# A change to a kernel

A Trainium2 kernel in raw Bass. Each change is traced through the code before it is run; then its result is given, and at the end why.

## The inputs

From the reference program:

~~~python
D_MODEL = 1024
BATCH = 1
SEQ = 256
DEPTH = 2
CHUNK = 64
HEAD_DIM = 64
N_SELF_HEADS = 12
N_DIFF_HEADS = 6
N_MEM_HEADS = 4
N_MEM = 256
SELF_WIDTH = N_SELF_HEADS * HEAD_DIM
MEM_WIDTH = N_MEM_HEADS * HEAD_DIM
IN_WIDTH = 3 * SELF_WIDTH + MEM_WIDTH
LEFT_CHUNKS = 8
BAND = (LEFT_CHUNKS + 1) * CHUNK
REL_CLIP = 128
N_REL = 2 * REL_CLIP + 1
Q_BLOCK = 128
D_FF = 2816
ROPE_THETA = 10000.0
EPS = 1e-6
NEG_INF = -1e30
N_MIXERS = 2
N_A_LAYERS = (DEPTH + 1) // 2
N_B_LAYERS = DEPTH // 2
DEPTH_2 = 1
N_MIXERS_2 = 3
N_LAYERS_A = len(range(0, DEPTH_2, N_MIXERS_2))
N_LAYERS_B = len(range(1, DEPTH_2, N_MIXERS_2))
N_LAYERS_C = len(range(2, DEPTH_2, N_MIXERS_2))
DEEPNORM_ALPHA = (2.0 * DEPTH_2) ** 0.25
DEEPNORM_BETA = (8.0 * DEPTH_2) ** -0.25
LN_EPS = 1e-5
A_HEADS = 8
A_HEAD_DIM = D_MODEL // A_HEADS
MOBA_BLOCK = 256
MOBA_TOPK = 3
MOBA_Q_CHUNK = 16
REL_BUCKETS = 32
REL_MAX_DIST = 128
B_GROUPS = 8
B_WIDTH = 2 * D_MODEL
B_CHUNK = 128
C_HEADS = 4
C_CHUNK = 64
def setup_inputs(seed=0):
    out = dict(first_inputs(seed))
    for name, value in second_inputs(seed + 1).items():
        if name != "x":
            out[name + "_2"] = value
    return out
def setup_inputs(seed=0):
    import zlib
    import numpy as np
    out = dict(_drawn_inputs(seed))
    spreads = {}
    factors = {'mem_norm': 6.696,
     'mem_q_norm': 8.0,
     'mem_k_norm': 8.0,
     'a_q_norm': 4.641,
     'a_k_norm': 6.18,
     'b_q_norm': 2.953,
     'b_k_norm': 2.827,
     'b_lambda_k1': 2.8,
     'b_lambda_k2': 2.752,
     'b_subln': 3.146,
     'moe_b_router_2': 2.833,
     'moe_b_gate_up_2': 8.0,
     'moe_b_down_2': 8.0}
    for name, (base, spread) in spreads.items():
        noise = np.random.default_rng([zlib.crc32(name.encode()), seed]).standard_normal(out[name].shape)
        drawn = base * np.exp(spread * noise) if base else spread * noise
        out[name] = __import__('jax').numpy.asarray(drawn.astype(out[name].dtype))
    for name, factor in factors.items():
        out[name] = (out[name] * factor).astype(out[name].dtype)
    return out
~~~

## The kernel

This version passes the check below. Parts that the changes do not touch are left out, as marked.

~~~python
from contextlib import ExitStack
import math
import numpy as np
import concourse.bass as bass
from concourse import mybir
F32 = mybir.dt.float32
F32R = mybir.dt.float32r
BF16 = mybir.dt.bfloat16
I32 = mybir.dt.int32
ALU = mybir.AluOpType
ACT = mybir.ActivationFunctionType
AX = mybir.AxisListType
P = 128
D = 1024
KT = D // P
TB = 2
S = TB * P
# ... lines 18 to 38 left out
CH = 2048
RAW = 6
CUT = 3
# ... lines 42 to 52 left out
ROUNDS = S // SLOTS
# ... lines 54 to 70 left out
def build(nc, a, out):
    with ExitStack() as ctx:
        sem = lambda name: ctx.enter_context(nc.semaphore(name))
        def sb(name, shape, dt=F32, stack=ctx):
            return stack.enter_context(nc.sbuf_tensor("sb_" + name, shape, dt))
        raw = sb("raw", [P, RAW, CH])
        cuts = ExitStack()
        w_hi = sb("w_hi", [P, CUT, CH], F32R, cuts)
        w_lo = sb("w_lo", [P, CUT, CH], F32R, cuts)
        cuts.close()
        w_free = sb("w_free", [P, 2 * CUT, CH])
        x = sb("x", [P, TB, D])
        nat_more = sb("nat_more", [P, 2, CH])
        nat, more_raw = nat_more[:, 0, :].rearrange("p (b d) -> p b d", b=TB), nat_more[:, 1, :]
        ident = sb("ident", [P, P])
        gcol = sb("gcol", [P, 80])
        grow = sb("grow", [P, P])
# ... lines 88 to 95 left out
        wr = sb("wr", [P, KT, N_E], stack=router_rows)
# ... lines 97 to 130 left out
        pickT = sb("pickT", [P, S], F32R, late)
        gate = sb("gate", [P, TB, EV], stack=late)
        place = sb("place", [P, TB, EV], stack=late)
        lgT = sb("lgT", [2 * N_E, S], stack=late)
# ... lines 135 to 144 left out
        centred_T = sb("centred_T", [P, TB, KT, P], stack=router_turned)
        router_turned.close()
        turned_rows = ExitStack()
        xT_hi = sb("xT_hi", [P, KT, S], F32R, turned_rows)
        xT_lo = sb("xT_lo", [P, KT, S], F32R, turned_rows)
# ... lines 150 to 155 left out
        row_scale = sb("row_scale", [P, S], stack=ffn)
# ... lines 157 to 159 left out
        qkT = sb("qkT", [P, 16, S], stack=att)
        kvm = sb("kvm", [P, TB, 512], stack=att)
        prob = sb("prob", [P, 2, 4, S], stack=att)
# ... lines 163 to 167 left out
        kept_0 = sb("kept_0", [P, CH], stack=moe)
        ln0_gain = sb("ln0_gain", [P, D], stack=first_gain)
        first_gain.close()
        xs_even = sb("xs_even", [P, KT, 2, SLOTS], stack=moe)
        kept_1 = sb("kept_1", [P, CH], stack=moe)
        ln0_bias = sb("ln0_bias", [P, D], stack=first_bias)
        first_bias.close()
        xs_odd = sb("xs_odd", [P, KT, 2, SLOTS], stack=moe)
        late_raw = sb("late_raw", [P, 2, CH], stack=moe)
        kept_more = sb("kept_more", [P, 2, CH], stack=moe)
# ... lines 178 to 188 left out
        slots = [t.rearrange("p a n -> p (a n)") for t in (
            raw[:, 0:2, :], raw[:, 2:4, :], late_raw[:], nat_more[:], raw[:, 4:6, :], w_free[:, 0:2, :], w_free[:, 2:4, :],
# ... lines 191 to 194 left out
        ps = ctx.enter_context(nc.psum_tensor("ps", [P, 8, 512], F32))
        qk_flat = qkT[:].rearrange("p a b -> p (a b)")
        rel_rows = probT[:].rearrange("p a b c -> p (a b c)")
        strip = more_raw.rearrange("p (h w) -> p h w", h=8)
        strip_b = nat[:, 0, :].rearrange("p (h w) -> p h w", h=4)
        mem = prob[:].rearrange("p a b c -> p (a b c)").rearrange("p (b d) -> p b d", b=TB)
        ext = nc.dram_tensor("ext", (3, 12, 512), F32)
# ... lines 202 to 207 stand in the diff
        up_limited = sem("up_limited")
        flip_loaded = sem("flip_loaded")
        bias_loaded, bias_step, bias_made = sem("bias_loaded"), sem("bias_step"), sem("bias_made")
        gcol_turned, qscale_made = sem("gcol_turned"), sem("qscale_made")
# ... lines 212 to 216 left out
        spread, row_scale_made, gate_scaled = sem("spread"), sem("row_scale_made"), sem("gate_scaled")
# ... lines 218 to 279 left out
        strip_parts = [w[:, (c_out(0) + 2) % CUT, :].rearrange("p (h w) -> p h w", h=8) for w in (w_hi, w_lo)]
# ... lines 281 to 324 left out
        def _(sp):
            def load_chunk(c, src, laps=0, shape=None):
                if not isinstance(laps, int) or c + LAP * laps >= RAW:
                    sp.wait_ge(lo_made, LAP * laps + (c - RAW + 1))
                dst = raw[:, c % RAW, :].rearrange("p (a n) -> p a n", a=shape)
                sp.dma_start(dst, src).then_inc(raw_loaded[c % RAW], 16)
            def ffn_chunks(c0, wg, wu, wd):
                gsrc = lambda w, j: w.rearrange("(k p) f -> p k f", p=P)[:, :, bass.ds(j * 256, 256)]
                dsrc = lambda j: wd.rearrange("(j k p) n -> j p k n", p=P, k=2)[j]
# ... lines 334 to 344 stand in the diff
                        c = c0 + 2 + 3 * jj
                        load_chunk(c, gsrc(wg, j), it, shape=KT)
                        load_chunk(c + 1, gsrc(wu, j), it, shape=KT)
                        load_chunk(c + 2, dsl(j - 1), it, shape=2)
# ... lines 349 to 354 left out
                load_chunk(c0 + FFN_C - 1, dsl(FFN_PAIRS - 1), shape=2)
            def product_chunks(c0, w, order):
                for n, col in enumerate(order):
                    for h in range(2):
                        src = w[h * 512:(h + 1) * 512, col * 512:(col + 1) * 512].rearrange("(k p) n -> p k n", p=P)
                        load_chunk(c0 + 2 * n + h, src, shape=4)
# ... lines 361 to 370 left out
            sp.dma_start(ident[:], a["c_ident"]).then_inc(ident_loaded, 16)
# ... lines 372 to 385 left out
            for i in range(2):
                ffn_chunks(c_ffn1(i), a["ffn1_w_gate"][i], a["ffn1_w_up"][i], a["ffn1_w_down"][i])
                if i == 0:
                    sp.wait_ge(bias_made, 1)
                    sp.dma_start(qk_flat[:, 0:4 * S], a["c_rel"]).then_inc(rel_loaded, 16)
# ... lines 391 to 405 left out
            sp.dma_start(qk_flat[0:32, 0:2 * S], a["c_t5"]).then_inc(rel_loaded, 16)
# ... lines 407 to 438 left out
            def step_loads(e, s, laps=0, first=0):
                if first == 0:
# ... lines 441 to 444 left out
                for j in range(max(1, first), 4):
# ... lines 446 to 450 left out
            for j in range(2):
                sp.wait_ge(lo_made, MOE_C0 - RAW + 2 * j + 2)
# ... lines 453 to 463 left out
            sp.wait_ge(lo_made, MOE_C0)
# ... lines 465 to 472 left out
            step_loads(0, 0, first=2)
# ... lines 474 to 503 left out
        def _(pool):
# ... lines 505 to 508 left out
            for t in range(2):
# ... lines 510 to 515 left out
                for r in range(3):
                    if r:
                        pool.tensor_tensor(src, src, part, ALU.subtract).then_inc(bias_step, 1)
# ... lines 519 to 523 left out
                    last = pool.tensor_copy(bias_parts[32 * r:32 * r + 32, t * D:(t + 1) * D],
                                            part[32 * r:32 * r + 32, :])
                    if t < 1 or r < 2:
                        last.then_inc(bias_step, 1)
                        n += 1
                        pool.wait_ge(bias_step, n)
            last.then_inc(bias_made, 1)
# ... lines 531 to 542 left out
            pool.wait_ge(gcol_turned, 2)
            pool.tensor_scalar(grow[:], ident[:], ALPHA, None, ALU.mult).then_inc(scale_made, 1)
# ... lines 545 to 547 left out
        def _(sc):
            def cut(c, laps=0):
                sc.wait_ge(raw_loaded[c % RAW], 16 * (c // RAW + 1) + 16 * laps)
                if c >= CUT:
                    sc.wait_ge(chunk_used, c + 1 + LAP * laps - CUT)
                sc.activation(w_hi[:, c % CUT, :], raw[:, c % RAW, :], ACT.Copy).then_inc(hi_made, 1)
            def warm(func):
                sc.activation(stat[:, 12:13], stat[:, 14:15], func)
            def norm(n, t, src, ready=None):
# ... lines 557 to 559 left out
                for b in range(TB):
                    if ready:
                        sc.wait_ge(*ready[b])
# ... lines 563 to 567 left out
            def row_sums(n, b, ready):
                sc.wait_ge(*ready)
# ... lines 570 to 573 left out
            def both_sums(f, ready):
                i, which = f // 2, (T_FFN1, T_FFN2)[f % 2]
                sc.wait_ge(turned, 4 * t_of(i, which))
                for b in range(TB):
                    row_sums(n_of(i, which), b, ready[b])
            def turn(t, gain=None, base=0, part=range(4)):
                for q in part:
                    sc.wait_ge(turned, 4 * t + q + 1)
                    if gain is None:
                        sc.activation(xT_hi[:, 2 * q:2 * q + 2, :].rearrange("p a b -> p (a b)"), ps[:, q, :],
                                      ACT.Copy).then_inc(turn_hi, 1)
                    else:
                        for k in (2 * q, 2 * q + 1):
                            ins = sc.activation(xT_hi[:, k, :], ps[:, base + q, (k % 2) * S:(k % 2 + 1) * S],
                                                ACT.Identity, scale=gcol[:, gain + k:gain + k + 1])
                        ins.then_inc(turn_hi, 1)
            def ffn_step(g, c, slot, laps=0):
# ... lines 591 to 593 left out
                sc.activation(a_hi[:, slot, :], act[:, slot, :], ACT.Copy).then_inc(act_hi, 1)
            def ffn_phase(f, c0, ready, others=(), last=None):
                cut(c0 + AHEAD)
                both_sums(f, ready)
                cut(c0 + 1 + AHEAD)
                sc.wait_ge(spread, f + 1)
                sc.activation(row_scale[:], ps[:, 7, 0:S], ACT.Copy).then_inc(row_scale_made, 1)
                ffn_step(FFN_PAIRS * f, c0, 0)
                def two_steps(it):
                    for jj in range(2):
                        c = c0 + 2 + 3 * jj
                        cut(c + AHEAD, it)
                        cut(c + 1 + AHEAD, it)
                        ffn_step(2 * it + (FFN_PAIRS * f + 1 + jj), c, 1 - jj, it)
                        cut(c + 2 + AHEAD, it)
                for it, other in enumerate(others):
                    two_steps(it)
                    other()
                with sc.Fori(len(others), (FFN_PAIRS - 1) // 2) as it:
                    two_steps(it)
                cut(c0 + FFN_C - 1 + AHEAD)
                if last:
                    last()
            def project(g0, c0, order, dst, during=None, heads_of=None, before_second=None, before_read=None):
                for n, col in enumerate(order):
# ... lines 619 to 621 left out
                    if ahead and not late:
                        cut(c + AHEAD)
                    if n and heads_of is not None:
                        head_roots(heads_of, n)
                    if late:
                        cut(c + AHEAD)
                    if before_second:
                        before_second(n)
                    if ahead:
                        cut(c + 1 + AHEAD)
# ... lines 632 to 639 left out
                    ins = sc.activation(dst[:, :, 512 * col:512 * (col + 1)], ps[:, bank:bank + 2, :], ACT.Copy)
# ... lines 641 to 644 left out
            def tile_copies(w, kind, tiles, pairs_before):
                for m, tile in enumerate(tiles):
                    t = tile % 8
                    sc.wait_ge(qk_turned, 8 * w + pairs_before + m // 2 + 1)
                    src = ps[:, t // 2, (t % 2) * S:(t % 2 + 1) * S]
                    if is_key(kind, tile):
                        ins = sc.activation(qkT[:, tile, :], src, ACT.Copy)
# ... lines 652 to 655 left out
                    else:
                        ins = sc.activation(qkT[:, tile, :], src, ACT.Copy, scale=HD ** -0.5)
                    ins.then_inc(tiles_copied, 1)
            def moba_keys():
                for t in range(8):
                    sc.wait_ge(qk_turned, 8 * 2 + 4 + t // 2 + 1)
                    sc.activation(qkT[:, 8 + t, :], ps[:, t // 2, (t % 2) * S:(t % 2 + 1) * S],
                                  ACT.Copy).then_inc(k_copied, 1)
# ... lines 664 to 666 left out
            def attend(u0, groups, later_tiles=None, ending=None):
                turned_out = not groups[-1]["diff"]
                def exps(n):
                    g, u, p = groups[n], u0 + n, (u0 + n) % 2
                    sc.wait_ge(max_made, u + 1)
                    for h in range(4):
                        src = ps[:, 2 * p + h % 2, (h // 2) * S:(h // 2) * S + g["nk"] * P]
# ... lines 674 to 676 left out
                def output_parts(n):
# ... lines 678 to 680 left out
                    sc.activation(turned_outputs(xT_hi, u, g), src, ACT.Copy).then_inc(o_hi, 1)
# ... lines 682 to 694 left out
                def strip_part(h):
                    sc.activation(strip_parts[0][:, h:h + 4, :], strip[:, h:h + 4, :], ACT.Copy).then_inc(strip_hi, 1)
                def remainder():
# ... lines 698 to 703 left out
                    for n in range(len(groups)):
# ... lines 705 to 709 left out
                        sc.activation(probT[:].rearrange("p a b c -> p (a b c)")[:, 0:m],
                                      ps[:, 4:6, :].rearrange("p a b -> p (a b)")[:, 0:m],
                                      ACT.Copy).then_inc(probT_made, 1)
# ... lines 713 to 731 left out
            def first_layer_norm():
                warm(ACT.Sqrt)
                for b in range(TB):
                    sc.wait_ge(ln_var, b + 1)
                    sc.activation(stat[:, 4 + b:5 + b], stat[:, 2 + b:3 + b], ACT.Sqrt).then_inc(ln_std, 1)
                    for h in range(2):
                        sc.wait_ge(rows_turned, 2 * b + h + 1)
                        sc.activation(centred_T[:, b, 4 * h:4 * h + 4, :].rearrange("p k t -> p (k t)"), ps[:, 2 * b + h, :],
                                      ACT.Copy).then_inc(rows_copied, 1)
                sc.wait_ge(ln_std, TB)
                warm(ACT.Exp)
            def last_layer_norm(more):
# ... lines 744 to 749 left out
                sc.activation(stat[:, 9:10], stat[:, 8:9], ACT.Copy, scale=-1.0 / D).then_inc(last_mean, 1)
# ... lines 751 to 767 left out
            def memory_norm(i):
                sc.wait_ge(mem_loaded, 16 * (i + 1))
                sc.wait_ge(qscale_made, 5)
                norm(n_of(i, T_MEM), t_of(i, T_MEM), mem)
                if i == 0:
                    sc.wait_ge(flip_loaded, 16)
                    sc.activation(flip_r[:], flip[:], ACT.Copy).then_inc(flip_cut, 1)
            gain_rows = [a[name].rearrange("i (k p) -> (i k) p", p=P) for name in ("ffn1_norm", "mem_norm", "mix_norm", "ffn2_norm")]
            sc.dma_start(grow[0:16, :], gain_rows[0]).then_inc(first_gains_loaded, 16)
            for n in range(1, 4):
                sc.dma_start(grow[16 * n:16 * n + 16, :], gain_rows[n]).then_inc(rows_loaded, 16)
            for r, name, n in ((64, "mem_q_norm", 2), (66, "mem_k_norm", 2), (68, "a_q_norm", 1), (69, "a_k_norm", 1)):
                sc.dma_start(grow[r:r + n, :].rearrange("i (h d) -> i h d", h=2),
                             bass.AP(a[name].tensor, a[name].offset, [[HD, n], [0, 2], [1, HD]])).then_inc(rows_loaded, 16)
            sc.dma_start(grow[70:78, :], a["ln_b_2"][0, 0].rearrange("(k p) -> k p", p=P)).then_inc(rows_loaded, 16)
            sc.wait_ge(eps_made, 2)
            for i in range(2):
                kind = ("rel", "diff")[i]
                rows = lambda n: [(x_updated, n + b) for b in range(TB)]
                warm(ACT.Sqrt)
                if i == 0:
# ... lines 789 to 800 stand in the diff
                norm(n_of(i, T_MIX), t_of(i, T_MIX), x, rows(4 * i + 1))
                cut(c_in(i))
                cut(c_in(i) + 1)
                turn(t_of(i, T_MIX), gain0[T_MIX] + 8 * i, 2, range(2))
                sc.wait_ge(chunk_used, c_kv(i) + 2)
                sc.activation(kvm[:], ps[:, 0:2, :], ACT.Copy).then_inc(proj_read, 1)
# ... lines 807 to 826 left out
                ffn_phase(2 * i + 1, c_ffn2(i), ((out_added, i + 1), (proj_read, g_out(i) + 2)), (lambda_exps, nothing, nothing, sines) if i == 0 else ())
# ... lines 828 to 836 left out
            def read_gate(t, laps):
                sc.wait_ge(chunk_used, used_no(t, laps))
                sc.activation(gate_part, ps[:, 0, :], ACT.Copy).then_inc(gate_read, 1)
            def gate_rows(e, bank=3):
                sc.wait_ge(folded, 2 * e + 1)
                sc.activation(m_sig, ps[:, bank, :], ACT.Sigmoid, scale=SWIGLU_ALPHA).then_inc(m_sig_made, 1)
                sc.activation(m_g, ps[:, bank, :], ACT.Copy).then_inc(m_g_made, 1)
            def turned_picks(e, par):
                sc.wait_ge(pickT_turned, e + 1)
                sc.activation(pickT[:], ps[:, 3, 0:S], ACT.Copy)
                sc.activation(slot_gate[:, par:par + 1], ps[:, 3, S:S + 1], ACT.Copy).then_inc(pickT_made, 1)
# ... lines 848 to 871 left out
            def first_round():
                for s in range(LOOP_S[0]):
                    step(0, s, 0)
                    if s == BIAS_STEP:
                        sc.wait_ge(gates_turned, 1)
                        sc.activation(lgT[0:N_E, :], ps[0:N_E, 3, 0:S], ACT.Copy).then_inc(gates_copied, 1)
# ... lines 878 to 902 left out
        def _(ve):
            def cut(c, laps=0):
                ve.wait_ge(hi_made, c + 1 + LAP * laps)
                ve.tensor_tensor(w_lo[:, c % CUT, :], raw[:, c % RAW, :], w_hi[:, c % CUT, :].bitcast(F32),
                                 ALU.subtract).then_inc(lo_made, 1)
            def cut_half(c, h):
                cols = slice(h * CH // 2, (h + 1) * CH // 2)
                ve.wait_ge(hi_made, c + 1)
                ins = ve.tensor_tensor(w_lo[:, c % CUT, cols], raw[:, c % RAW, cols], w_hi[:, c % CUT, cols].bitcast(F32),
                                       ALU.subtract)
                if h:
                    ins.then_inc(lo_made, 1)
# ... lines 915 to 924 left out
            def turn(t, gain=None, base=0, part=range(4)):
                for q in part:
                    ve.wait_ge(turn_hi, 4 * t + q + 1)
                    hi = xT_hi[:, 2 * q:2 * q + 2, :].bitcast(F32)
                    if gain is None:
                        ve.tensor_tensor(xT_lo[:, 2 * q:2 * q + 2, :].rearrange("p a b -> p (a b)"), ps[:, q, :],
                                         hi.rearrange("p a b -> p (a b)"), ALU.subtract).then_inc(turn_lo, 1)
                    else:
                        for k in (2 * q, 2 * q + 1):
                            ins = ve.scalar_tensor_tensor(
                                out=xT_lo[:, k, :], in0=ps[:, base + q, (k % 2) * S:(k % 2 + 1) * S],
                                scalar=gcol[:, gain + k:gain + k + 1], in1=xT_hi[:, k, :].bitcast(F32),
                                op0=ALU.mult, op1=ALU.subtract)
                        ins.then_inc(turn_lo, 1)
            def ffn_step(g, c, slot, laps=0):
                by_block = lambda t: t.rearrange("p (f s) -> p f s", f=2)
                over = row_scale[:].unsqueeze(1).to_broadcast([P, 2, S])
# ... lines 942 to 947 left out
                ve.tensor_tensor(by_block(own), by_block(own), over, ALU.mult).then_inc(gated_made, 1)
                ve.wait_ge(gated_made, 2 * g + 2)
                ve.wait_ge(chunk_used, c + 2 + LAP * laps)
                ve.tensor_tensor(act[:, slot, :], ps[:, 2 * slot + 1, :], gated[:, slot, :], ALU.mult).then_inc(act_made, 1)
# ... lines 952 to 961 stand in the diff
                    for jj in range(2):
                        c = c0 + 2 + 3 * jj
                        cut(c + AHEAD, it)
                        cut(c + 1 + AHEAD, it)
                        ffn_step(2 * it + (FFN_PAIRS * f + 1 + jj), c, 1 - jj, it)
                        cut(c + 2 + AHEAD, it)
                for it, other in enumerate(others):
                    two_steps(it)
                    other()
                with ve.Fori(len(others), (FFN_PAIRS - 1) // 2) as it:
                    two_steps(it)
                if last:
                    cut(c0 + FFN_C - 1 + AHEAD)
                    last()
                else:
                    cut_half(c0 + FFN_C - 1 + AHEAD, 0)
                ve.wait_ge(down_half, 2 * f + 1)
                ve.scalar_tensor_tensor(out=x[:, 0, :], in0=ps[:, 4:6, :].rearrange("p a b -> p (a b)"), scalar=0.5,
                                        in1=x[:, 0, :], op0=ALU.mult, op1=ALU.add).then_inc(x_updated, 1)
                for h in range(2):
                    if h and first_tile:
                        first_tile()
                    ve.wait_ge(*((down_half, 2 * f + 2), (chunk_used, c0 + FFN_C))[h])
                    cols = x[:, 1, 512 * h:512 * (h + 1)]
                    ve.scalar_tensor_tensor(out=cols, in0=ps[:, 6 + h, :], scalar=0.5, in1=cols, op0=ALU.mult,
                                            op1=ALU.add).then_inc((x_half, x_updated)[h], 1)
            def project(g0, c0, n_groups, add=None, heads_of=None, stats=None, before_heads=None, before_second=None,
                        after_cuts=None, outs_before=0, bank0=4, first_tile=None):
                for n in range(n_groups):
# ... lines 991 to 993 left out
                    if ahead and not late:
                        cut(c + AHEAD)
# ... lines 996 to 999 left out
                    if late:
                        cut(c + AHEAD)
                    if before_second:
                        before_second(n)
                    if first_tile and n == n_groups - 1:
                        cut_half(c + 1 + AHEAD, 0)
                    elif ahead:
                        cut(c + 1 + AHEAD)
# ... lines 1008 to 1012 left out
                    if n == n_groups - 1:
                        for b in range(TB):
                            if b and first_tile:
                                first_tile()
# ... lines 1017 to 1036 left out
            def head_norms(i, n):
# ... lines 1038 to 1069 left out
                if i == 1 and n > 1:
# ... lines 1071 to 1085 left out
                    step(ve.tensor_tensor(both[:, :, :, h0], both[:, :, :, h0], crossed[:, :, :, h1], ALU.subtract))
# ... lines 1087 to 1089 left out
            def moba_queries():
                for t in range(8):
                    ve.wait_ge(qk_turned, 8 * 2 + t // 2 + 1)
                    ve.tensor_scalar(qkT[:, t, :], ps[:, t // 2, (t % 2) * S:(t % 2 + 1) * S], P ** -0.5, None,
                                     ALU.mult).then_inc(q_copied, 1)
            def attend(u0, groups):
# ... lines 1096 to 1103 left out
                def follow(n):
# ... lines 1105 to 1114 left out
                    if g["diff"]:
# ... lines 1116 to 1124 left out
                        for h in range(2):
                            ve.scalar_tensor_tensor(out=prob[:, p, 2 * h, keys], in0=prob[:, p, 2 * h, keys],
                                                    scalar=soft[:, p, 8 + 2 * h:9 + 2 * h], in1=prob[:, p, 2 * h + 1, keys],
                                                    op0=ALU.mult, op1=ALU.subtract).then_inc(mixed, 1)
                def outputs(n):
                    g, u, p = groups[n], u0 + n, (u0 + n) % 2
                    k, dv = g["n"], g["dv"]
                    if turned_out:
                        ve.wait_ge(o_hi, s0 + n + 1)
                        src = ps[:, 6 + p, 0:k * dv].rearrange("p (t q) -> p t q", q=P)
                        ve.tensor_tensor(turned_outputs(xT_lo, u, g), src, turned_outputs(xT_hi, u, g).bitcast(F32),
                                         ALU.subtract).then_inc(o_made, 1)
# ... lines 1137 to 1151 left out
                def strip_rest(h):
                    ve.wait_ge(strip_hi, h // 4 + 1)
                    ve.tensor_tensor(strip_parts[1][:, h:h + 4, :], strip[:, h:h + 4, :],
                                     strip_parts[0][:, h:h + 4, :].bitcast(F32), ALU.subtract).then_inc(strip_lo, 1)
# ... lines 1156 to 1183 left out
            def first_layer_norm(b):
# ... lines 1185 to 1189 left out
                def centre(b):
                    ve.wait_ge(moe_loaded, MOE_LOADS)
                    for h in range(2):
                        cols = slice(512 * h, 512 * (h + 1))
                        ve.scalar_tensor_tensor(out=x[:, b, cols], in0=x[:, b, cols], scalar=mean_var[:, b, 0:1],
                                                in1=ln0_gain[:, cols], op0=ALU.subtract, op1=ALU.mult).then_inc(centred, 1)
# ... lines 1196 to 1206 left out
            def last_layer_norm(more):
# ... lines 1208 to 1220 left out
                ve.scalar_tensor_tensor(out=x[:, 0, :], in0=rows(0), scalar=mean_var[:, 0, 0:1], in1=ln1_gain,
                                        op0=ALU.subtract, op1=ALU.mult).then_inc(ln_step, 1)
# ... lines 1223 to 1233 left out
                    ve.scalar_tensor_tensor(out=x[:, 1, cols], in0=x[:, 1, cols], scalar=stat[:, 7:8], in1=ln1_bias[:, cols],
                                            op0=ALU.mult, op1=ALU.add).then_inc(ln_rows, 1)
            ve.wait_ge(gcol_turned, 1)
            ve.tensor_copy(gcol[:, 0:16], ps[:, 6, 0:16]).then_inc(qscale_made, 1)
# ... lines 1238 to 1244 stand in the diff
                                            in1=gcol[:, k:k + 1], op0=ALU.mult, op1=ALU.mult).then_inc(qscale_made, 1)
                ve.wait_ge(qscale_made, 5)
            def lambdas():
                ve.wait_ge(small_loaded, 16 * 9)
# ... lines 1249 to 1258 left out
            def turns():
                ve.wait_ge(lam_exp, 1)
                ve.tensor_tensor(lam[:, 4:5], lam[:, 2:3], lam[:, 3:4], ALU.subtract).then_inc(lam_step, 1)
# ... lines 1262 to 1291 left out
                        ve.tensor_tensor(turn_by[:, t, b].rearrange("p w (h d) -> p (w h) d", h=2),
                                         bc[:, 4 * HD:6 * HD].rearrange("p (h d) -> p h d", h=4),
                                         trig[:, b, t, :].unsqueeze(1).to_broadcast([P, 4, 32]), ALU.mult).then_inc(trig_gains, 1)
            def nothing():
                pass
# ... lines 1297 to 1318 stand in the diff
                if i == 0:
                    ve.wait_ge(ext_turned, 1)
                    ve.tensor_copy(ang[:, 0, 0:24], ps[:, 7, 0:24]).then_inc(ext_made, 1)
                cut(c_in(i) + 1)
# ... lines 1323 to 1337 left out
                project(g_out(i), c_out(i), 2, add=1.0, outs_before=i, bank0=4 * i, first_tile=lambda: turn(*own, range(1)))
# ... lines 1339 to 1342 left out
                ffn_phase(2 * i + 1, c_ffn2(i), (lambdas, turns, reduced, tables) if i == 0 else (),
                          first_tile=lambda: turn(*after, range(1)))
# ... lines 1345 to 1350 left out
            ve.memset(row_by_distance(8)[:, S:512], NEG).then_inc(ext_copied, 1)
# ... lines 1352 to 1388 left out
            for b in range(TB):
                ve.tensor_scalar(share[:, b, :], lg[:, b, :], top8[:, b, 0:1], None, ALU.subtract).then_inc(shifted, 1)
# ... lines 1391 to 1417 left out
            def outputs(e, par, bank=2):
                ve.wait_ge(y_hi_made, e + 1)
                ve.scalar_tensor_tensor(out=y_lo[:], in0=ps[:, bank, :],
                                        scalar=slot_gate[:, par:par + 1], in1=y_hi[:].bitcast(F32),
                                        op0=ALU.mult, op1=ALU.subtract).then_inc(y_lo_made, 1)
# ... lines 1423 to 1513 left out
        def _(pe):
# ... lines 1515 to 1518 left out
            def keep_busy(n, bank, wide=True):
                for _ in range(n):
                    if wide:
                        pe.matmul(ps[:, bank, :], flip_bf[0:96, :], bias_parts[:, 0:512], start=True, stop=True)
                    else:
                        pe.matmul(ps[:, bank, 0:P], ident[:], ident[:], start=True, stop=True)
            def turn_block(src, b, tiles, base=0, signal=False):
                for q in tiles:
                    for k in (2 * q, 2 * q + 1):
                        o = (k % 2) * S + b * P
                        ins = pe.transpose(ps[:, base + q, o:o + P], src[:, b, k * P:(k + 1) * P], ident[:])
                    if signal:
                        ins.then_inc(turned, 1)
            def turn(src, ready, blocks=range(TB), last=TB - 1, base=0):
                for m, b in enumerate(blocks):
                    pe.wait_ge(*ready[m])
                    turn_block(src, b, range(4), base, b == last)
# ... lines 1536 to 1543 left out
            def rows_of(ready, count):
                return [(ready, count), (ready, count + 1)]
            def spread_scales(f):
                pe.wait_ge(rstd_made, TB * n_of(f // 2, (T_FFN1, T_FFN2)[f % 2]) + TB)
                for b in range(TB):
                    ins = pe.matmul(ps[:, 7, b * P:(b + 1) * P], stat[:, 6 + b:7 + b].to_broadcast([P, P]), ident[:],
# ... lines 1550 to 1554 left out
            def ffn_in(c, bank, laps=0):
                pe.wait_ge(lo_made, c + 1 + LAP * laps)
                s = c % CUT
                for f in range(2):
                    for k in range(KT):
                        w = slice(k * 256 + f * P, k * 256 + (f + 1) * P)
                        ins = three(ps[:, bank, f * S:(f + 1) * S], w_hi[:, s, w], w_lo[:, s, w],
# ... lines 1562 to 1575 stand in the diff
                        l_hi, l_lo = w_hi[:, s, w], w_lo[:, s, w]
                        pe.matmul(o, l_hi, xT_hi[:, k, :], start=k == 0 and f == 0, stop=False, skip_group_check=True)
                        pe.matmul(o, l_hi, xT_lo[:, k, :], start=False, stop=False, skip_group_check=True)
                        ins = pe.matmul(o, l_lo, xT_hi[:, k, :], start=False, stop=k == KT - 1, skip_group_check=True)
                ins.then_inc(chunk_used, 1)
            def ffn_out(c, slot, g, first=False, last=False, laps=0, x_ahead=None):
                pe.wait_ge(act_lo, g + 1)
                pe.wait_ge(lo_made, c + 1 + LAP * laps)
                s = c % CUT
                def rows(b, k, h):
                    l = slice(k * S + b * P, k * S + (b + 1) * P)
                    w = slice(k * D + h * 512, k * D + (h + 1) * 512)
                    return three(ps[:, 4 + 2 * b + h, :], a_hi[:, slot, l], a_lo[:, slot, l],
                                 w_hi[:, s, w], w_lo[:, s, w], first and k == 0, last and k == 1)
                if not last:
# ... lines 1591 to 1602 left out
                if x_ahead:
                    x_ahead()
                rows(1, 0, 1)
                rows(1, 1, 1).then_inc(chunk_used, 1)
# ... lines 1607 to 1613 stand in the diff
                        pe.wait_ge(act_made, g - 1)
# ... lines 1615 to 1620 stand in the diff
                    for jj in range(2):
                        step(1 - jj, c0 + 2 + 3 * jj, it, False, 2 * it + (g0 + 1 + jj))
                pe.wait_ge(act_made, g0 + FFN_PAIRS)
                if ahead:
                    ahead()
                ffn_out(c0 + FFN_C - 1, 0, g0 + FFN_PAIRS - 1, last=True, x_ahead=x_ahead)
            def out_rows(g0, c0, n, h, b, ks=range(4)):
                g, c = g0 + n, c0 + 2 * n + h
                pe.wait_ge(lo_made, c + 1)
                s = c % CUT
                for k in ks:
# ... lines 1632 to 1634 left out
                    ins = three(ps[:, 2 * (g % 2) + b, :], xT_hi[:, kk, l], xT_lo[:, kk, l], w_hi[:, s, w], w_lo[:, s, w],
                                kk == 0, kk == KT - 1)
                return ins
            def project_out(g0, c0, u0, n_groups, done, x_ahead=None):
                pe.wait_ge(o_made, u0 + done[1])
# ... lines 1640 to 1653 left out
            def project(g0, c0, n_groups, t, between=None, bank0=4, half=False, x_ahead=None, rest=None):
                for n in range(n_groups):
# ... lines 1656 to 1658 left out
                    for h in range(2):
                        c = c0 + 2 * n + h
                        pe.wait_ge(lo_made, c + 1)
                        s = c % CUT
                        for b in range(TB):
                            for k in range(4):
# ... lines 1665 to 1671 left out
                                ins = three(ps[:, bank0 + 2 * (g % 2) + b, :], xT_hi[:, kk, l], xT_lo[:, kk, l],
                                            w_hi[:, s, w], w_lo[:, s, w], kk == 0, kk == KT - 1)
# ... lines 1674 to 1680 left out
            def turn_tiles(kind, tiles):
                v = pr_view(kind)
                for tile in tiles:
                    t = tile % 8
                    for b in range(TB):
# ... lines 1686 to 1692 left out
                        o = (t % 2) * S + b * P
                        ins = pe.transpose(ps[:, t // 2, o:o + P], src, ident[:])
                    if t % 2:
                        ins.then_inc(qk_turned, 1)
            def attend(u0, groups, kind, w):
                turned_out, s0 = not groups[-1]["diff"], 8 if u0 == u_moba else 0
                def scores(n):
# ... lines 1700 to 1714 left out
                    at = lambda h: ps[:, 2 * p + h % 2, (h // 2) * S:(h // 2) * S + nk]
# ... lines 1716 to 1735 left out
                def values(n):
# ... lines 1737 to 1745 left out
                    for h in range(g["n"]):
                        row = 2 * h if g["diff"] else h
                        for k in range(g["nk"]):
                            col = (h * g["nk"] + k) * P
                            ins = pe.transpose(ps[:, 4 + col // 512, col % 512:col % 512 + P],
                                               prob[:, p, row, k * P:(k + 1) * P], ident[:])
# ... lines 1752 to 1781 left out
                last = g_in(w) + 5 if w < 2 else g_moba + 6
# ... lines 1783 to 1787 left out
                def first_rows_out(b, ks=range(4)):
                    g, c, done = (g_moba_out, c_moba_out, (1, 3)) if w == 2 else (g_out(w), c_out(w), (4, 6))
                    pe.wait_ge(proj_read, g)
                    pe.wait_ge(o_made, u0 + done[1 - b])
# ... lines 1792 to 1794 left out
                def remainder(later_tiles=None, first_block=None):
                    for n in range(len(groups)):
                        if n == 0:
                            pe.wait_ge(proj_read, last - 1)
# ... lines 1799 to 1801 left out
                        if n == 0:
                            if later_tiles:
                                later_tiles()
                            pe.wait_ge(proj_read, last)
# ... lines 1806 to 1820 left out
                        first_rows_out(0)
                    if g_last_diff:
                        first_block()
                return opening, remainder
# ... lines 1825 to 1837 stand in the diff
                def mix_rows(n, h):
                    if h == 1:
                        return
                    if i == 0:
# ... lines 1842 to 1845 left out
                        for k in range(2):
                            ins = pe.transpose(ps[:, 7, 12 * k:12 * k + 12], rel_rows[0:12, 1 + k * P:1 + (k + 1) * P],
                                               ident[0:12, 0:12])
# ... lines 1849 to 1882 left out
                else:
                    remainder(later_tiles, lambda: turn(nat, [(sub_normed, 1)], (1,), last=0))
                    pe.wait_ge(o_made, u_layer(1) + 8)
                    turn(nat, [(sub_normed, 2)], (0,), last=0)
                    project(g_out(i), c_out(i), 2, t_of(i, T_O), half=True, x_ahead=x_ahead)
                ffn_phase(2 * i + 1, c_ffn2(i), t_of(i, T_FFN2),
# ... lines 1889 to 1915 left out
            def residual(b, h):
                pe.wait_ge(scale_made, 1)
                pe.wait_ge(rows_normed, 2 * h + b + 1)
                pe.matmul(ps[:, 4 + 2 * b + h, :], grow[:], x[:, b, h * 512:(h + 1) * 512], start=True, stop=True)
            def turn_centred(b):
                for h in range(2):
                    pe.wait_ge(centred, 2 * b + h + 1)
                    for k in range(4):
                        kk = 4 * h + k
                        ins = pe.transpose(ps[:, 2 * b + h, k * P:(k + 1) * P], x[:, b, kk * P:(kk + 1) * P], ident[:])
                    ins.then_inc(rows_turned, 1)
            def logits(b):
                for k in range(KT):
                    if k % 4 == 0:
                        pe.wait_ge(rows_copied, 2 * b + k // 4 + 1)
                    ins = pe.matmul(ps[:, 0, b * N_E:(b + 1) * N_E], centred_T[:, b, k, :], wr[:, k, :],
                                    start=k == 0, stop=k == KT - 1)
# ... lines 1933 to 1936 left out
            for k in range(KT):
                ins = pe.matmul(ps[:, 7, 0:N_E], gcol[:, 70 + k:71 + k].to_broadcast([P, P]), wr[:, k, :], start=k == 0,
                                stop=k == KT - 1)
# ... lines 1940 to 1962 left out
            def scatter(last=None):
                for y in (y_hi, y_lo):
                    if last is not None:
                        pe.wait_ge((y_lo_made, y_hi_made)[y is y_hi], last)
                    for b in range(TB):
                        for h in range(2):
                            ins = pe.matmul(ps[:, 4 + 2 * b + h, :], pickT[halves[h], b * P:(b + 1) * P], y[halves[h], :],
                                            start=False, stop=False, skip_group_check=True)
                            if last is not None and y is y_lo:
# ... lines 1972 to 1977 left out
            def gate_up_rows(left, t, j, laps, r):
                pe.wait_ge(slot_loaded[t % RING], loaded_no(t, laps, r))
                for k in range(2):
                    for bank in range(2):
                        for h in range(2):
                            w = slots[t % RING][:, k * CH + bank * D + h * 512:k * CH + bank * D + (h + 1) * 512]
# ... lines 1984 to 2007 left out
            def turn_rows(part, bank):
                by_row = part.rearrange("q (p k) -> q k p", k=4)
                for i in range(4):
                    ins = pe.transpose(ps[:, bank, P * i:P * (i + 1)], by_row[:, i, :], ident[:])
                ins.then_inc(folded, 1)
            def turn_picks(base4, s):
                pe.wait_ge(quad_gates_made, base4 + s // 4 + 1)
                for b in range(TB):
                    own = pick[:, (s // 2) % 2, b, SLOTS * (s % 2):SLOTS * (s % 2 + 1)]
                    for half in halves:
                        pe.matmul(ps[half, 3, b * P:(b + 1) * P], own, ident[:], start=True, stop=True)
                for half in halves:
                    for b in range(TB):
                        own = pick[:, (s // 2) % 2, b, SLOTS * (s % 2):SLOTS * (s % 2 + 1)]
                        ins = pe.matmul(ps[half, 3, S:S + 1], own, quad_gate[:, b, s % 4:s % 4 + 1],
# ... lines 2023 to 2197 left out
~~~

## The check

Each version is built for the chip and then run in the instruction-level simulator with its race detector on. The run must end, and the outputs must be finite and agree with the reference within bounds. A version can fail by a data race, a semaphore race, a deadlock, NaN or inf, wrong values, a read of memory that it has not written, or a refusal by the build. The simulator fills memory that was never written with NaN and refuses most reads of bytes that still belong to an earlier tile.

## Change 1, to the kernel above

~~~diff
--- before.py
+++ after.py
@@ -202,6 +202,7 @@
         raw_loaded = [sem(f"raw_loaded{i}") for i in range(RAW)]
         hi_made, lo_made, chunk_used = sem("hi_made"), sem("lo_made"), sem("chunk_used")
         first_hi, first_lo = sem("first_hi"), sem("first_lo")
+        next_quarter, second_half = sem("next_quarter"), sem("second_half")
         x_loaded, ident_loaded, rows_loaded = [sem(f"x_loaded{b}") for b in range(TB)], sem("ident_loaded"), sem("rows_loaded")
         first_gains_loaded, first_loaded = sem("first_gains_loaded"), sem("first_loaded")
         small_loaded = sem("small_loaded")
@@ -334,11 +335,15 @@
                 dsl = lambda j: wd[bass.ds(j * 256, 256), :].rearrange("(k p) n -> p k n", p=P)
                 if c0 == 0:
                     first = raw[:, 0, :].rearrange("p (a n) -> p a n", a=KT)
-                    sp.dma_start(first[:, 0:4, :], gsrc(wg, 0)[:, 0:4, :]).then_inc(first_loaded, 16)
+                    sp.dma_start(first[:, 0:2, :], gsrc(wg, 0)[:, 0:2, :]).then_inc(first_loaded, 16)
+                    sp.dma_start(first[:, 2:4, :], gsrc(wg, 0)[:, 2:4, :]).then_inc(next_quarter, 16)
                     sp.dma_start(first[:, 4:8, :], gsrc(wg, 0)[:, 4:8, :]).then_inc(raw_loaded[0], 16)
+                    second = raw[:, 1, :].rearrange("p (a n) -> p a n", a=KT)
+                    sp.dma_start(second[:, 0:4, :], gsrc(wu, 0)[:, 0:4, :]).then_inc(second_half, 16)
+                    sp.dma_start(second[:, 4:8, :], gsrc(wu, 0)[:, 4:8, :]).then_inc(raw_loaded[1], 16)
                 else:
                     load_chunk(c0, gsrc(wg, 0), shape=KT)
-                load_chunk(c0 + 1, gsrc(wu, 0), shape=KT)
+                    load_chunk(c0 + 1, gsrc(wu, 0), shape=KT)
                 def two_steps(it):
                     for jj in range(2):
                         j = 1 + jj + 2 * it
@@ -789,12 +794,17 @@
                     sc.wait_ge(qscale_made, 1)
                     turn(0, gain0[T_FFN1], 0, range(1))
                     sc.wait_ge(first_loaded, 16)
-                    sc.activation(w_hi[:, 0, 0:CH // 2], raw[:, 0, 0:CH // 2], ACT.Copy).then_inc(first_hi, 1)
+                    sc.activation(w_hi[:, 0, 0:CH // 4], raw[:, 0, 0:CH // 4], ACT.Copy).then_inc(first_hi, 1)
+                    sc.wait_ge(next_quarter, 16)
+                    sc.activation(w_hi[:, 0, CH // 4:CH // 2], raw[:, 0, CH // 4:CH // 2], ACT.Copy).then_inc(first_hi, 1)
                     turn(0, gain0[T_FFN1], 0, range(1, 2))
                     sc.wait_ge(raw_loaded[0], 16)
                     sc.activation(w_hi[:, 0, CH // 2:CH], raw[:, 0, CH // 2:CH], ACT.Copy).then_inc(hi_made, 1)
                     turn(0, gain0[T_FFN1], 0, range(2, 4))
-                    cut(1)
+                    sc.wait_ge(second_half, 16)
+                    sc.activation(w_hi[:, 1, 0:CH // 2], raw[:, 1, 0:CH // 2], ACT.Copy).then_inc(first_hi, 1)
+                    sc.wait_ge(raw_loaded[1], 16)
+                    sc.activation(w_hi[:, 1, CH // 2:CH], raw[:, 1, CH // 2:CH], ACT.Copy).then_inc(hi_made, 1)
                 else:
                     turn(t_of(i, T_FFN1), gain0[T_FFN1] + 8 * i)
                 ffn_phase(2 * i, c_ffn1(i), rows(3) if i else [(x_loaded[b], 16) for b in range(TB)], (nothing, lambda: memory_norm(i)), lambda: turn(t_of(i, T_MEM), gain0[T_MEM] + 8 * i))
@@ -952,10 +962,12 @@
                 ve.wait_ge(act_hi, g + 1)
                 ve.tensor_tensor(a_lo[:, slot, :], act[:, slot, :], a_hi[:, slot, :].bitcast(F32),
                                  ALU.subtract).then_inc(act_lo, 1)
-            def ffn_phase(f, c0, others=(), last=None, first_tile=None):
+            def ffn_phase(f, c0, others=(), before_first=None, last=None, first_tile=None):
                 cut(c0 + AHEAD)
                 row_scales(n_of(f // 2, (T_FFN1, T_FFN2)[f % 2]))
                 cut(c0 + 1 + AHEAD)
+                if before_first:
+                    before_first()
                 ve.wait_ge(row_scale_made, f + 1)
                 ffn_step(FFN_PAIRS * f, c0, 0)
                 def two_steps(it):
@@ -1238,7 +1250,7 @@
             ve.wait_ge(qscale_made, 1)
             def other_gains():
                 ve.wait_ge(gcol_turned, 2)
-                ve.tensor_copy(gcol[:, 16:78], ps[:, 7, 16:78]).then_inc(qscale_made, 1)
+                ve.tensor_copy(gcol[:, 16:78], ps[:, 7, S + 16:S + 78]).then_inc(qscale_made, 1)
                 ve.wait_ge(qscale_made, 2)
                 for n, (q, k) in enumerate(((64, 66), (65, 67), (68, 69))):
                     ve.scalar_tensor_tensor(out=qscale[:, n:n + 1], in0=gcol[:, q:q + 1], scalar=HD ** -0.5,
@@ -1297,22 +1309,24 @@
             for i in range(2):
                 kind = ("rel", "diff")[i]
                 if i == 0:
+                    def first_rest(c, lo, hi, ready, done):
+                        ve.wait_ge(*ready)
+                        ve.tensor_tensor(w_lo[:, c, lo:hi], raw[:, c, lo:hi], w_hi[:, c, lo:hi].bitcast(F32),
+                                         ALU.subtract).then_inc(done, 1)
                     turn(0, gain0[T_FFN1], 0, range(1))
-                    ve.wait_ge(first_hi, 1)
-                    ve.tensor_tensor(w_lo[:, 0, 0:CH // 2], raw[:, 0, 0:CH // 2], w_hi[:, 0, 0:CH // 2].bitcast(F32),
-                                     ALU.subtract).then_inc(first_lo, 1)
+                    first_rest(0, 0, CH // 4, (first_hi, 1), first_lo)
+                    first_rest(0, CH // 4, CH // 2, (first_hi, 2), first_lo)
                     turn(0, gain0[T_FFN1], 0, range(1, 2))
-                    ve.wait_ge(hi_made, 1)
-                    ve.tensor_tensor(w_lo[:, 0, CH // 2:CH], raw[:, 0, CH // 2:CH], w_hi[:, 0, CH // 2:CH].bitcast(F32),
-                                     ALU.subtract).then_inc(lo_made, 1)
+                    first_rest(0, CH // 2, CH, (hi_made, 1), lo_made)
                     turn(0, gain0[T_FFN1], 0, range(2, 4))
-                    cut(1)
-                    other_gains()
+                    first_rest(1, 0, CH // 2, (first_hi, 3), first_lo)
+                    first_rest(1, CH // 2, CH, (hi_made, 2), lo_made)
                 else:
                     turn(t_of(i, T_FFN1), gain0[T_FFN1] + 8 * i, 0, range(1, 2))
                     cut_half(c_ffn1(i) + 1, 1)
                     turn(t_of(i, T_FFN1), gain0[T_FFN1] + 8 * i, 0, range(2, 4))
                 ffn_phase(2 * i, c_ffn1(i), (nothing, lambda: norm(n_of(i, T_MEM), mem)),
+                          None if i else other_gains,
                           lambda: turn(t_of(i, T_MEM), gain0[T_MEM] + 8 * i))
                 norm(n_of(i, T_MIX), x)
                 cut(c_in(i))
@@ -1562,14 +1576,17 @@
                                     xT_hi[:, k, :], xT_lo[:, k, :], k == 0, k == KT - 1)
                 ins.then_inc(chunk_used, 1)
             def ffn_in_by_tiles(c, bank, t, rest):
-                pe.wait_ge(*((lo_made, c + 1) if t else (first_lo, 1)))
+                if t or c > 1:
+                    pe.wait_ge(lo_made, c + 1)
                 s = c % CUT
                 for k in range(KT):
                     if k == 2 and rest:
                         rest()
                     turned_tile(t, k)
-                    if t == 0 and k == KT // 2:
-                        pe.wait_ge(lo_made, 1)
+                    if t == 0 and c < 2 and k in (0, 2):
+                        pe.wait_ge(first_lo, 3 if c else 1 + k // 2)
+                    if t == 0 and c < 2 and k == KT // 2:
+                        pe.wait_ge(lo_made, c + 1)
                     for f in range(2):
                         o = ps[:, bank, f * S:(f + 1) * S]
                         w = slice(k * 256 + f * P, k * 256 + (f + 1) * P)
@@ -1607,7 +1624,10 @@
             def ffn_phase(f, c0, t, ahead=None, rest=None, x_ahead=None):
                 g0 = FFN_PAIRS * f
                 ffn_in_by_tiles(c0, 0, t, rest)
-                ffn_in(c0 + 1, 1)
+                if f:
+                    ffn_in(c0 + 1, 1)
+                else:
+                    ffn_in_by_tiles(c0 + 1, 1, t, None)
                 spread_scales(f)
                 def step(slot, c, laps, first, g):
                     if not first:
@@ -1615,6 +1635,9 @@
                     ffn_in(c, 2 * slot, laps)
                     ffn_in(c + 1, 2 * slot + 1, laps)
                     ffn_out(c + 2, 1 - slot, g - 1, first=first, laps=laps)
+                if f == 0:
+                    pe.wait_ge(rows_loaded, 16 * 8)
+                    pe.transpose(ps[:, 7, S:S + 78], grow[0:78, :], ident[0:78, 0:78]).then_inc(gcol_turned, 1)
                 step(1, c0 + 2, 0, True, g0 + 1)
                 step(0, c0 + 5, 0, False, g0 + 2)
                 with pe.Fori(1, (FFN_PAIRS - 1) // 2) as it:
@@ -1825,13 +1848,12 @@
             pe.wait_ge(ident_loaded, 16)
             pe.wait_ge(first_gains_loaded, 16)
             pe.transpose(ps[:, 6, 0:16], grow[0:16, :], ident[0:16, 0:16]).then_inc(gcol_turned, 1)
-            keep_busy(3, 3, wide=False)
+            keep_busy(8, 5, wide=False)
             for i in range(2):
                 kind = ("rel", "diff")[i]
                 if i == 0:
                     turn(x, [(x_loaded[b], 16) for b in range(TB)])
-                    pe.wait_ge(rows_loaded, 16 * 8)
-                    pe.transpose(ps[:, 7, 0:78], grow[0:78, :], ident[0:78, 0:78]).then_inc(gcol_turned, 1)
+                    keep_busy(6, 5, wide=False)
                 ffn_phase(2 * i, c_ffn1(i), t_of(i, T_FFN1),
                           lambda: turn(nat, rows_of(normed, TB * normed_of(i, T_MEM) + 1)),
                           rest=(lambda: turn_x_rest((x_updated, 4))) if i else None)
~~~

### Trace

1. Hunks in the diff's order.
 - New semaphores `next_quarter` and `second_half`.
 - SP: chunk 0 arrives as k 0:2, 2:4 and 4:8, chunk 1 as two halves, into `raw[:,0]` and `raw[:,1]`.
 - ACT: `w_hi[:,0]` is cut in three pieces and `w_hi[:,1]` in two, signalled by `first_hi` and `hi_made`.
 - DVE: `ffn_phase` gains `before_first`, called after `cut(c0 + 1 + AHEAD)`.
 - DVE: `other_gains` reads `ps[:, 7, S + 16:S + 78]` instead of `ps[:, 7, 16:78]`.
 - DVE: `first_rest` makes five `w_lo` pieces, and `other_gains` moves into `before_first`.
 - PE: `ffn_in_by_tiles` has new `first_lo`/`lo_made` waits and serves chunk 1 when f is 0.
 - PE: the 78-row `grow` transpose moves to after `spread_scales`, into bank 7 columns 256:334.
 - PE: `keep_busy` becomes 8 and 6 matmuls into bank 5.

2. Do the split loads and cuts cover the chunks? CH is 2048, a k tile is 256 columns and KT is 8. For chunk 0, k 0:2 is columns 0:512, equal to `CH // 4`; 2:4 is 512:1024; 4:8 is 1024:2048. Chunk 1 splits at 1024. ACT waits on each piece's own semaphore (`first_loaded`, `next_quarter`, `raw_loaded[0]`, `second_half`, `raw_loaded[1]`), 16 each. `raw_loaded[0]` and `raw_loaded[1]` still gain 16 per chunk, so `16 * (c // RAW + 1)` stays right for chunks 6 and 7. For `c0 != 0` the second load is inside the `else`, still once. Coverage is complete.

3. Are the counts for the cuts right? ACT gives `first_hi` 1, 2, then `hi_made` 1, then `first_hi` 3, then `hi_made` 2. DVE waits `first_hi` 1, 2, `hi_made` 1, `first_hi` 3, `hi_made` 2, in that order, giving `first_lo` 1, 2, `lo_made` 1, `first_lo` 3, `lo_made` 2. PE for c=0 waits `first_lo` 1 at k=0, 2 at k=2, and `lo_made` 1 at k=4. For c=1 it waits `first_lo` 3 at k=0 and k=2, and `lo_made` 2 at k=4. Each reads only columns already cut. For f=1 and beyond, t is nonzero or c exceeds 1, so `lo_made` is awaited at the start. `ffn_in_by_tiles` still increments `chunk_used` once, so later chunk counts hold. These counts close.

4. Can the refill of `raw[:,0]` or `raw[:,1]` pass its readers? Chunk 6 waits `lo_made` 1 and chunk 7 waits 2. DVE's last pieces follow the earlier ones, whose ACT readers they awaited. That closes.

5. Does moving `other_gains` lock anything? DVE runs `row_scales`, the chunk cut, then waits `gcol_turned` 2. PE reaches that transpose after `spread_scales(0)`, which needs `rstd_made`, produced after work DVE has already issued. `rows_loaded` reaches 128 from eight DMAs: three gain blocks, four norms and one bias, which matches `16 * 8`. ACT's `qscale_made` 5 is in `memory_norm`, run after two steps, while DVE supplies it before its first step. Pool's overwrite of `grow` waits `gcol_turned` 2, so it still follows the transpose. No cycle appears. The other printed DVE call of `ffn_phase` passes `first_tile` by keyword, so the new parameter does not shift it.

6. Is the moved gain read of written bytes? The transpose of `grow[0:78, :]` gives [128, 78] at columns 256:334; DVE reads 272:334, rows 16 to 77. The layout fits, and `gcol` 0:16 came from bank 6 earlier. `gcol` 16:78 is next needed by later norms, after `qscale_made`.

7. Bank 5 for `keep_busy`: the turn uses banks 0 to 3, the first gains bank 6. No other printed reader uses bank 5 before `ffn_out` starts with `first`, which follows on PE. That closes.

8. Bank 7 now has two users in one window. `spread_scales(0)` writes `ps[:, 7, b * P:(b + 1) * P]`, columns 0:256. ACT then does `sc.wait_ge(spread, f + 1)` and reads `ps[:, 7, 0:S]` into `row_scale`. PE's very next instructions are `pe.wait_ge(rows_loaded, 16 * 8)` and the transpose into `ps[:, 7, S:S + 78]`. What keeps ACT's read and PE's write apart? `rows_loaded` comes from DMAs issued at the kernel's head and is probably long met. No printed wait on `row_scale_made` stands on PE before the transpose. The spread increment releases ACT just as PE goes on. Columns are disjoint, but all 128 partitions of one bank are shared. The Trainium skill's PSUM page states that two engines on one bank and quadrant collide even on disjoint columns.

9. The same window holds a second pair. DVE waits `gcol_turned` 2 and copies from bank 7, and only afterwards executes `ve.wait_ge(row_scale_made, f + 1)`. ACT's 256-column read of bank 7 is thus not ordered against DVE's read either. That page counts read against read as a collision too.

10. Did the old order have this? There the transpose preceded `ffn_phase`, and DVE's copy out of bank 7 came before its `row_scales`, which leads to `rstd_made`, on which `spread_scales` waits. The change removes that chain. Later users are safe: `ffn_out` writes bank 7 only after `act_lo`, which follows both reads. The tail of `spread_scales` is left out; it must raise `spread` for ACT, and nothing printed suggests a wait there.

11. Weighing: cuts, loads, counts and the moved gain values hold. The open fault is bank 7, PE's transpose against ACT's `row_scale` read, close together on any likely schedule, with DVE's read behind it. Values would be right if only bytes mattered, so the forecast is a reported PSUM bank conflict, with a pass remaining possible if disjoint columns are accepted.

Verdict before the run: it fails with a data race (chance of passing: 27 in 100).

### Result

The version failed with a data race.

~~~text
PsumBankConflict: PSUM bank conflict (core 0): Activation READ(ps) and the earlier PE WRITE(ps) both use PSUM bank 7, partitions 0-31, and nothing orders them: the earlier instruction is PE instruction #130 and engine Activation is only synchronized with PE instructions through #129.
Prior Instruction I-5745 :  PE Matmult wait:S[rows_loaded]>=128 out=[dt.float32@ps_set+3840:[[4096, 128], [1, 78]]] in=[dt.float32@sb_ident_set:[[128, 78], [1, 78]], dt.float32@sb_grow_set:[[128, 78], [1, 128]]] start_tensor_calc=True stop_tensor_calc=True is_transpose=True tile_size=(128, 128) tile_position=(0, 0)  update:S[gcol_turned]++1
Current Instruction I-1427 : ACT Activation wait:S[spread]>=1 out=[dt.float32@sb_row_scale_set:[[256, 128], [1, 256]]] in=[dt.float32@ps_set+3584:[[4096, 128], [1, 256]], 0, 1, 0] func=ActivationFunctionType.Copy  update:S[row_scale_made]++1
~~~

## Trying a fix

Step 8 found this fault: PE instruction #130, I-5745, is the `grow` transpose into bank 7, and I-1427 is the `row_scale` copy. A PE wait for `row_scale_made` 1 orders them; DVE's copy, step 9's pair, then follows through `gcol_turned` 2.

~~~diff
--- before.py
+++ after.py
@@ -1637,4 +1637,5 @@
                     ffn_out(c + 2, 1 - slot, g - 1, first=first, laps=laps)
                 if f == 0:
+                    pe.wait_ge(row_scale_made, 1)
                     pe.wait_ge(rows_loaded, 16 * 8)
                     pe.transpose(ps[:, 7, S:S + 78], grow[0:78, :], ident[0:78, 0:78]).then_inc(gcol_turned, 1)
~~~

ACT's read completes before PE writes bank 7, and DVE reads only after that write. ACT reaches `row_scale_made` 1 through `spread` 1 and chunk cuts, which need nothing from `other_gains`, so no cycle is seen. The second increment follows `spread` 2, which PE raises after this wait, so the count is safe. Likely to pass; a hidden fault in the new waits or left-out lines is the remaining risk. Chance of passing: 88 in 100.

The patched version passed the check.

The run confirms that waiting for `row_scale_made` clears the reported conflict; the patched version was not run on a chip. It cures the fault by real order, and DVE's copy follows by `gcol_turned`. It gives up the overlap of PE's transpose with ACT's copy. Bank 6, which DVE has already copied out, looks by the printed lines like another place for the transpose. The argument that the new wait closes no cycle rests partly on left-out lines: the value of `AHEAD`, and the body of `row_sums`, which ACT also runs before its copy.

## Why change 1 failed

The PSUM page of the Trainium skill counts accesses by bank and 32-partition quadrant, so disjoint columns protect nothing. Before the change, DVE emptied bank 7 ahead of `row_scales`, which likely led through `rstd_made` to `spread_scales`; the body of `row_scales` is left out.

On a chip the page reports `PSUM_COLLISION` and damaged reads when such accesses overlap. No chip run is shown (not run).

The trace in hindsight. Step 8 decided it, naming the reported pair; the message settles its doubt, and step 10's, about the left-out end of `spread_scales`. Step 5 is false in saying `memory_norm` is "run after two steps": ACT makes one `ffn_step`, then two `two_steps` calls of two each, so five steps precede it. The conclusion there stands, since DVE raises `qscale_made` to 5 (1 + 1 + 3) before its first step. Step 9's second fault, ACT's read against DVE's read of bank 7, follows from the printed order but is not in the message; in the patched version it is ordered too, because DVE waits for a transpose that now follows ACT's read. Step 10's path to `rstd_made` rests on the left-out `row_scales`, and step 8's `rows_loaded` "probably long met" is a guess. Step 6 is false in saying that `gcol` 16:78 is "next needed by later norms": `other_gains` itself reads its columns 64 to 69 right after `ve.wait_ge(qscale_made, 2)`. Its conclusion stands, since that wait follows the copy.

To carry over. When a PSUM access is moved, check by bank and quadrant, not by columns, that waits order it, directly or through a chain, with every other engine's read or write there.
